# A change to a kernel

A Trainium2 kernel in raw Bass. Each change is traced through the code before it is run; then its result is given, and at the end why.

## The inputs

From the reference program:

~~~python
D_MODEL = 1024
BATCH = 1
SEQ = 512
DEPTH = 2
GRID_W = 64
CTX_LEN = 256
N_MIXERS = 2
D_FF = 4 * D_MODEL
N_MOD = 6
NORM_EPS = 1e-6
MLA_HEADS = 8
MLA_NOPE = 128
MLA_ROPE = 64
MLA_V = 128
MLA_Q_RANK = 384
MLA_KV_RANK = 256
ROPE_BASE = 10000.0
Q_BLOCK = 128
GLA_HEADS = 4
GLA_DK = D_MODEL // 2 // GLA_HEADS
GLA_DV = D_MODEL // GLA_HEADS
GLA_GATE_RANK = 16
GLA_TAU = 16.0
GLA_CHUNK = 64
N_MIXERS_2 = 4
DN_ALPHA = (2.0 * DEPTH) ** 0.25
DN_BETA = (8.0 * DEPTH) ** -0.25
LN_EPS = 1e-5
GDN_HEADS = 8
GDN_DK = D_MODEL // GDN_HEADS
GDN_DV = D_MODEL // GDN_HEADS
GDN_CONV = 4
GDN_CHUNK = 64
RET_HEADS = 4
RET_DK = D_MODEL // RET_HEADS
RET_DV = 2 * D_MODEL // RET_HEADS
RET_CHUNK = 128
RET_ROPE_BASE = 10000.0
GMLP_CHUNK = 128
GMLP_WIDTH = 2 * D_MODEL
GMLP_GROUPS = 8
SB_HEADS = 16
SB_DH = D_MODEL // SB_HEADS
SB_BLOCK = 128
FFN_HIDDEN = ((8 * D_MODEL // 3 + 255) // 256) * 256
FFN_CONV = 3
F32 = jnp.float32
_drawn_inputs = setup_inputs
def setup_inputs(seed=0):
    out = dict(first_inputs(seed))
    for name, value in second_inputs(seed + 1).items():
        if name != "x":
            out[name + "_2"] = value
    return out
def setup_inputs(seed=0):
    import zlib
    import numpy as np
    out = dict(_drawn_inputs(seed))
    spreads = {}
    factors = {'mla_g_q': 8.0,
     'mla_g_kv': 5.35,
     'gla_b_gate': 3.069,
     'gla_g_o': 51.139,
     'cond_b_2': 34.928,
     'ada_b_2': 4.539,
     'ffn_conv_b_2': 8.0,
     'gdn_norm_w_2': 21.352}
    for name, (base, spread) in spreads.items():
        noise = np.random.default_rng([zlib.crc32(name.encode()), seed]).standard_normal(out[name].shape)
        drawn = base * np.exp(spread * noise) if base else spread * noise
        out[name] = jnp.asarray(drawn.astype(out[name].dtype))
    for name, factor in factors.items():
        out[name] = (out[name] * factor).astype(out[name].dtype)
    return out
~~~

## The kernel

This version passes the check below. Parts that the changes do not touch are left out, as marked.

~~~python
import numpy as np
import concourse.bass as bass
from concourse import mybir
from contextlib import ExitStack
ACT = mybir.ActivationFunctionType
ALU = mybir.AluOpType
F32 = mybir.dt.float32
F32R = mybir.dt.float32r
U32 = mybir.dt.uint32
XY = mybir.AxisListType.XY
P = 128
D = 1024
DB = D // P
CTX, SEQ = 256, 512
T = CTX + SEQ
# ... lines 16 to 20 left out
MLA_H, NOPE, ROPE, Q_RANK, KV_RANK = 8, 128, 64, 384, 256
# ... lines 22 to 64 left out
MOD_SLOTS, MOD_Q = 4, 2
MOD_K = DB // MOD_Q
MOD_CHUNKS = 6 * DB
MOD_IT, MOD_UNIT = MOD_CHUNKS // 4, MOD_CHUNKS // 8
# ... lines 69 to 79 left out
class Steps:
    def __init__(self, eng, sem):
        self.eng, self.sem, self.n, self.it, self.per, self.local = eng, sem, 0, None, 0, 0
    def did(self, ins):
        ins.then_inc(self.sem, 1)
        if self.it is None:
            self.n += 1
        else:
            self.local += 1
    def settle(self):
        v = self.n if self.it is None else self.it * self.per + (self.n + self.local)
        self.eng.wait_ge(self.sem, v)
    def enter(self, it, per):
        self.it, self.per, self.local = it, per, 0
    def leave(self, iterations):
        assert self.local == self.per, (self.local, self.per)
        self.n, self.it = self.n + iterations * self.per, None
def first_and_second_block(nc, A, out):
    ctx = ExitStack()
    with ctx:
        def sb(name, shape, dt=F32):
            return ctx.enter_context(nc.sbuf_tensor(name, shape, dt))
        def sem(name):
            return ctx.enter_context(nc.semaphore(name))
        xT = sb("xT", [P, DB, T])
        base_tab = sb("base_tab", [P, 2 * P])
        ident, ones = base_tab[:, 0:P], base_tab[:, P:2 * P]
        tab = sb("tab", [P, 2048])
        cols = sb("cols", [P, VEC_TILES, P])
# ... lines 109 to 114 stand in the diff
        gate1 = sb("gate1", [P, DB, 2, GATE_RANK])
        gate2 = sb("gate2", [GATE_RANK, 2, P])
        w_ab = sb("w_ab", [P, DB, 16])
        a_dt = sb("a_dt", [GDN_H, 3])
        d_row = sb("d_row", [GDN_H, 2, SEQ])
        d_col = sb("d_col", [P, 5, LT, GDN_H])
        with ExitStack() as plain:
            def first(name, shape):
                return plain.enter_context(nc.sbuf_tensor(name, shape, F32))
            hT = first("hT", [P, DB, T])
            arena = first("arena", [P, FFB * T])
            wring = [first(f"wring{s}", [P, 4096]) for s in range(2)]
        x_lo = sb("x_lo", [P, DB, T], F32R)
        hid_hi, hid_lo = sb("hid_hi", [P, DB, T], F32R), sb("hid_lo", [P, DB, T], F32R)
        x_hi = sb("x_hi", [P, DB, T], F32R)
        sb("others", [P, DB, T])
        w_lo, w_hi = [None, None], [None, None]
        for s in range(2):
            w_lo[s], w_hi[s] = sb(f"w_lo{s}", [P, 2048], F32R), sb(f"w_hi{s}", [P, 2048], F32R)
# ... lines 134 to 151 left out
        y_mlp = carve(DB, T)
        relu = sq
# ... lines 154 to 156 left out
        gpad = carve(2, SEQ + 2)
# ... lines 158 to 231 left out
        mod_w = [a.rearrange("p (k n) -> p k n", k=MOD_K)
                 for a in (tab[:, 0:512], tab[:, 512:1024], tab[:, 1024:1536], rstd[:, 0:512])]
        mod_acc = tab[:, 1536:2048].rearrange("p (s v n) -> p s v n", s=2, v=2)
# ... lines 235 to 243 left out
        tab_in, rtab_in = sem("tab_in"), sem("rtab_in")
        gate2_in = sem("gate2_in")
        out_done = sem("out_done")
        w_loaded = [sem(f"w_loaded{s}") for s in range(2)]
# ... lines 248 to 254 stand in the diff
        dve_step, act_step = sem("dve_step"), sem("act_step")
        vec_turned, cols_ready = sem("vec_turned"), sem("cols_ready")
        x_turned, x_moved = sem("x_turned"), sem("x_moved")
        c_ready, e_ready = sem("c_ready"), sem("e_ready")
        ada_done, mod_ready = sem("ada_done"), sem("mod_ready")
# ... lines 260 to 262 left out
        x_ready = sem("x_ready")
        n_sq, n_used = sem("n_sq"), sem("n_used")
        n_std = sem("n_std")
        n_mul, h_ready = sem("n_mul"), sem("h_ready")
# ... lines 267 to 270 left out
        relu_free = sem("relu_free")
# ... lines 272 to 281 left out
        f_conv, f_silu = sem("f_conv"), sem("f_silu")
# ... lines 283 to 317 left out
        def vec(name, i, n):
            t, r, _ = VEC[name]
            return cols[:, t, r + i:r + i + n]
# ... lines 321 to 325 left out
        def piece(phase, it, i, by=1):
# ... lines 327 to 344 left out
        def _(sp):
            def slot_free(stage, it, j):
                g = GROUP0[stage] + j
                if g >= 2:
                    sp.wait_ge(w_used, g + it * GROUPS[stage])
                return g % 2
            def load(stage, it, j, src, k, n):
                s = slot_free(stage, it, j)
                dst = wring[s][:, 0:k * n].rearrange("p (k n) -> p k n", k=k)
                sp.dma_start(dst, src).then_inc(w_loaded[s], 16)
# ... lines 355 to 359 left out
            def in_columns(stage, w, n, k):
# ... lines 361 to 365 left out
                with sp.Fori(0, its) as it:
                    for j in range(2):
                        load(stage, it, j, wv[:, :, bass.ds(it * (2 * n) + j * n, n)], k, n)
            def mod_pieces(phase, it, i):
                for q in range(MOD_Q):
                    s = mod_slot(i, q)
                    sp.wait_ge(mod_used[s], piece(phase, it, i))
                    sp.dma_start(mod_w[s], aw[phase + 1][:, MOD_K * q:MOD_K * (q + 1), bass.ds(
                        it * (MOD_IT * P) + i * P, P)]).then_inc(mod_loaded[s], 16)
            def mlp(i):
                w1, w2 = blocks(A["mlp_w1"][i]), blocks(A["mlp_w2"][i])
                sp.wait_ge(n_mul, 16 + 16 * i)
                with sp.Fori(0, 4) as it:
                    for g in range(8):
                        if g < 4:
                            load(f"mlp{i}", it, g, w1[:, :, bass.ds(it * D + g * 256, 256)], DB, 256)
                        else:
                            load(f"mlp{i}", it, g, w2[:, bass.ds(it * DB, DB), (g - 4) * 256:(g - 3) * 256], DB, 256)
                        for u in range(2 * g - 2, 2 * g if g < 7 else 2 * g + 1):
                            if u in MOD_AFTER:
                                mod_pieces(i, it, MOD_AFTER[u])
            def down(stage, w, k, phase=None):
                wv = blocks(w)
                if phase is not None:
                    sp.wait_ge(n_mul, 40)
                with sp.Fori(0, 4) as it:
                    for j in range(2):
                        load(stage, it, j, wv[:, :, bass.ds(it * (2 * P) + j * P, P)], k, P)
                        for i in range(j * MOD_UNIT, (j + 1) * MOD_UNIT if phase is not None else 0):
                            mod_pieces(phase, it, i)
# ... lines 396 to 399 left out
            with sp.Fori(0, MLA_H // 2) as it:
# ... lines 401 to 410 left out
            with sp.Fori(0, GLA_H) as it:
                sp.wait_ge(acc_ready, UNIT0["gla_head"] - UNITS["gla_head"] + 2 + it * UNITS["gla_head"])
                sp.dma_start(gate2[:, :, :], w2[:, :, bass.ds(it * P, P)]).then_inc(gate2_in, 16)
# ... lines 414 to 418 left out
            sp.wait_ge(g_done, GLA_H + 1)
# ... lines 420 to 432 left out
            def ffn(i):
                up = blocks(A["ffn_up_2"][i])
# ... lines 435 to 437 left out
                if i == 0:
                    sp.wait_ge(d_done, GDN_H // 2 + 1)
# ... lines 440 to 451 left out
            for t in range(LT):
                sp.wait_ge(o_moved, t + 1)
                sp.dma_start(out[0, t * P:(t + 1) * P, :], o_tok[:, t, :]).then_inc(out_done, 16)
            sp.wait_ge(out_done, 16 * LT)
        @block.tensor
        def _(pe):
# ... lines 458 to 468 left out
            def block_ready(k, after):
                if after is not None:
                    pe.wait_ge(h_ready, after + k + 1)
# ... lines 472 to 525 left out
            def mod_sum(phase, it, i, nv):
                pe.wait_ge(mod_used[mod_slot(i, MOD_Q - 1)], piece(phase, it, i) + 1)
# ... lines 528 to 633 left out
            def out_proj(stage, x, n, nk, per):
                for j in range(8):
# ... lines 636 to 638 left out
                    linear(unit(stage, j), w, (j % per) * P, x, n, nk).then_inc(acc_ready, 1)
# ... lines 640 to 653 left out
            def mlp(i, n):
# ... lines 655 to 659 left out
                with pe.Fori(0, 4) as it:
                    for u in range(16):
# ... lines 662 to 664 left out
                        for k in range(DB):
                            if u == 0:
                                input_split(k, DB * i)
                            if u == 8:
                                pe.wait_ge(relu_free, it * DB + (4 * DB * i + k + 3))
# ... lines 670 to 676 left out
            pe.wait_ge(mod_ready, 2)
# ... lines 678 to 894 left out
            def ffn(i):
                up = f"ffn{i}_up"
# ... lines 897 to 976 left out
            pe.wait_ge(x_ready, 64)
# ... lines 978 to 985 left out
        def _(act):
            st = Steps(act, act_step)
            f = act.activation
            def squares(name, src, n, ready=None):
                _, b0, nb = NORMS[name]
                for b in range(nb):
                    if ready is not None:
# ... lines 993 to 996 left out
            def deviation(name, n, width, e=0):
                k, b0, nb = NORMS[name]
                act.wait_ge(n_used, b0 + nb)
                i, o = (sc[:, 0, :, 0:HALF], halves(rstd)) if n == T else (sc[:, 0, 0, 0:n], rstd[:, 0:n])
                st.did(f(o, i, ACT.Ln, scale=1.0 / width, bias=eps[:, e:e + 1]))
                st.settle()
                f(o, o, ACT.Exp, scale=-0.5).then_inc(n_std, 1)
            def high_input(n, b, h0):
                act.wait_ge(h_ready, h0 + b + 1)
                f(x_hi[:, b, 0:n], hT[:, b, T - n:T], ACT.Copy).then_inc(x_high, 1)
            def affine(l, q, n, mul0, split=False):
                for b in range(DB):
                    act.wait_ge(n_mul, mul0 + b + 1)
                    if n == T:
                        f(hT[:, b, 0:CTX], hT[:, b, 0:CTX], ACT.Identity, scale=dcol[:, l, q, b, 1:2],
                          bias=mod[:, l, 24 * (q // 2) + b, 1:2])
                    f(hT[:, b, CTX:T], hT[:, b, CTX:T], ACT.Identity, scale=dcol[:, l, q, b, 0:1],
# ... lines 1014 to 1026 stand in the diff
                    f(xT[:, b, CTX:T], xT[:, b, CTX:T], ACT.Identity, scale=col("ln_g_2", (2 * l + i) * DB + b),
                      bias=col("ln_b_2", (2 * l + i) * DB + b)).then_inc(x_ready, 1)
            def x_at(b0, seq=False):
                return lambda b: act.wait_ge(x_ready, b0 + b + 1)
# ... lines 1031 to 1047 left out
            f(cs[:, :, 0], vec("c", 0, DB), ACT.Silu)
            f(cs[:, :, 1], vec("c_ctx", 0, DB), ACT.Silu).then_inc(c_ready, 1)
            for b in range(DB):
                act.wait_ge(x_turned, b + 1)
                f(xT[:, b, :], flat(sc[:, b % 2])[:, 0:T], ACT.Copy).then_inc(x_moved, 1)
            act.wait_ge(relu_free, 2)
            act.wait_ge(x_moved, DB)
            squares("h0", lambda b: xT[:, b, :], T)
            deviation("h0", T, D)
            act.wait_ge(mod_ready, 1)
# ... lines 1058 to 1063 left out
            scale = (NOPE + ROPE) ** -0.5
            with act.Fori(0, MLA_H // 2) as it:
                for n in range(2 * QT):
                    act.wait_ge(p_max, it * 12 + n + 1)
                    if n % QT < 2:
                        i, o = sc[:, n % 2, 0, 0:CTX], prob[:, n % 2, 0:CTX]
                    else:
                        i, o = sc[:, n % 2, :, 0:HALF], halves(prob[:, n % 2, :])
                    f(o, i, ACT.Exp, bias=small[:, n % 2, 1:2], scale=scale,
                      accum_out=small[:, n % 2, 2:3]).then_inc(p_exp, 1)
            def high_weights(stage, it, j):
                s = loaded(act, stage, it, j)
                f(w_hi[s][:, :], wring[s][:, 0:2048], ACT.Copy).then_inc(w_high, 1)
            def mlp(i, n):
                S = f"mlp{i}"
                def quarter(it, final):
                    for u in range(16):
                        if u % 2 == 0 and u < 14:
                            high_weights(S, it, u // 2 + 1)
                        elif u == 14 and not final:
                            high_weights(S, it + 1, 0)
                        if u < 8:
                            finished(act, S, it, u)
                            act.wait_ge(relu_free, it * 8 + (32 * i + u + 1))
                            r = relu[:, u % 2, 0:n]
                            if n == T:
                                free(f(halves(r), unit(S, u)[:, :, 0:HALF], ACT.Relu), S, u)
                            else:
# ... lines 1092 to 1097 stand in the diff
            emptied(act, "mla_pair", MLA_H // 2 - 1, 33)
            for k in range(DB):
                last = f(cs[:, k, 2:3], cs[:, k, 2:3], ACT.Silu, bias=col("cond_b", k))
            last.then_inc(e_ready, 1)
            y_all = lambda b: hT[:, b, :]
            y_seq = lambda b: hT[:, b, CTX:T]
            x_all = lambda b: xT[:, b, :]
# ... lines 1105 to 1114 stand in the diff
            act.wait_ge(mod_summed, 2 + MOD_CHUNKS)
            deviation("y0m", T, D)
            const(tab[:, 0:1024], A["tab_gla"], tab_in)
            squares("h1", x_all, T, x_at(8))
            deviation("h1", T, D)
            act.wait_ge(mod_ready, 3)
            affine(1, 0, T, 16)
            S = "gla_head"
            with act.Fori(0, GLA_H) as it:
                st.enter(it, 5)
                for d in range(2):
                    emptied(act, S, it, d)
                    st.did(f(g_l, g_z[:, d, :], ACT.Abs))
                    st.settle()
                    st.did(f(g_l, g_l, ACT.Exp, scale=-1.0))
                    st.settle()
                    f(g_l, g_l, ACT.Ln, bias=1.0).then_inc(gl_ready, 1)
                    finished(act, S, it, 2 + d)
                    if d == 0:
                        free(f(g_q, unit(S, 2)[:, 0, :], ACT.Copy, scale=P ** -0.5), S, 2)
                    else:
                        free(f(halves(g_k), unit(S, 3)[:, :, 0:HALF], ACT.Copy), S, 3)
                    act.wait_ge(gG_ready, it * 2 + d + 1)
                    f(g_qt[:, d, :], g_G[:, CTX:T], ACT.Exp, scale=1 / 16)
                    f(g_kt[:, d, :], g_G[:, CTX:T], ACT.Exp, scale=-1 / 16)
                    f(g_ke[:, d, :], g_z[:, d, :], ACT.Exp, scale=1 / 16)
                    f(g_et[:, d, :], g_tot[:, d, :], ACT.Exp, scale=1 / 16).then_inc(gE_ready, 1)
                for d in range(2):
                    finished(act, S, it, 7 + d)
                    free(f(g_kEt[:, d, :], flat(unit(S, 7 + d))[:, 0:5 * P], ACT.Copy), S, 7 + d)
# ... lines 1145 to 1150 left out
                act.wait_ge(gss_ready, it * 1 + 1)
                st.did(f(rstd[:, 0:SEQ], sc[:, 1, 0, :], ACT.Ln, scale=1.0 / GLA_DV, bias=eps[:, 0:1]))
                st.settle()
                f(rstd[:, 0:SEQ], rstd[:, 0:SEQ], ACT.Exp, scale=-0.5).then_inc(gdev_ready, 1)
# ... lines 1155 to 1163 stand in the diff
            act.wait_ge(mod_summed, 2 + 2 * MOD_CHUNKS)
            deviation("y1m", SEQ, D)
            const(tab[:, 0:1664], A["tab_gdn"], tab_in)
            act.wait_ge(mod_ready, 4)
            modulate(2, 0, 24)
# ... lines 1169 to 1173 left out
            st.did(f(sq[0:GDN_H, 0, 0:SEQ], rstd[0:GDN_H, 0:SEQ], ACT.Abs))
            st.settle()
            st.did(f(sq[0:GDN_H, 0, 0:SEQ], sq[0:GDN_H, 0, 0:SEQ], ACT.Exp, scale=-1.0))
            st.settle()
            f(sq[0:GDN_H, 0, 0:SEQ], sq[0:GDN_H, 0, 0:SEQ], ACT.Ln, bias=1.0).then_inc(d_ga, 1)
# ... lines 1179 to 1183 left out
            with act.Fori(0, GDN_H // 2) as it:
                for j in range(3):
                    act.wait_ge(d_conv, it * 3 + max(2, j + 1))
                    if j < 2:
                        act.wait_ge(qk_ready, it * 2 + j + 1)
                        f(d_cp[:, j, :, 3:SEQ + 3], sc[:, j], ACT.Copy).then_inc(qk_moved, 1)
                    else:
                        finished(act, S, it, 0)
                        free(f(d_cp[:, 0, :, 3:SEQ + 3], unit(S, 0), ACT.Copy), S, 0)
# ... lines 1193 to 1196 left out
                for r, (x, y) in enumerate(((d_q, d_Y), (d_k, d_U))):
# ... lines 1198 to 1206 left out
                    free(f(y, unit(S, 4 + 2 * r), ACT.Ln, bias=eps[:, 0:1]), S, 4 + 2 * r)
                    emptied(act, S, it, 4 + 2 * r)
                    f(y, y, ACT.Exp, scale=-0.5).then_inc(d_len, 1)
# ... lines 1210 to 1215 left out
                for l in range(7):
                    finished(act, S, it, 11 + 3 * l)
                    free(f(d_Y, unit(S, 11 + 3 * l), ACT.Copy), S, 11 + 3 * l)
                for c in range(LT):
                    t, j = slice(c * P, (c + 1) * P), 31 + 4 * c
                    finished(act, S, it, j + 1)
                    free(f(d_vn, unit(S, j + 1)[:, :, 0:P], ACT.Copy), S, j + 1)
                    finished(act, S, it, j + 2)
                    free(f(d_o[:, :, t], unit(S, j + 2)[:, :, 0:P], ACT.Copy), S, j + 2)
                emptied(act, S, it, 45)
                f(sq[:, :, 0:SEQ], d_o, ACT.Square).then_inc(d_sq, 1)
                finished(act, S, it, 47)
# ... lines 1228 to 1237 stand in the diff
                    high_weights(up, it, 1)
                    finished(act, up, it, 0)
                    act.wait_ge(f_conv, it * 1 + (HIDB // 2 * i + i + 1))
                    free(f(gpad[:, :, 2:SEQ + 2], unit(up, 0), ACT.Copy), up, 0)
                    act.wait_ge(f_conv, it * 1 + (HIDB // 2 * i + i + 2))
                    f(gsilu, gconv, ACT.Silu).then_inc(f_silu, 1)
                    if not final:
                        high_weights(up, it + 1, 0)
# ... lines 1246 to 1259 stand in the diff
                free(f(r_raw[:, 0], unit(S, 0), ACT.Copy), S, 0)
                finished(act, S, it, 1)
                free(f(r_raw[:, 1], unit(S, 1), ACT.Copy, scale=1 / 16), S, 1)
                act.wait_ge(r_done, it * 1 + 1)
# ... lines 1264 to 1269 left out
                    else:
                        emptied(act, S, it, 10)
                    f(r_sqr[:, b, :], r_o[:, b, :], ACT.Square).then_inc(r_sq, 1)
                finished(act, S, it, 11)
# ... lines 1274 to 1284 stand in the diff
            tt, ts, stt, cp = dve.tensor_tensor, dve.tensor_scalar, dve.scalar_tensor_tensor, dve.tensor_copy
            MUL, ADD, SUB, MIN, MAX = ALU.mult, ALU.add, ALU.subtract, ALU.min, ALU.max
# ... lines 1287 to 1296 stand in the diff
                    st.did(tt(y[:, b], y[:, b], rstd[:, 0:n], MUL))
                st.settle()
                for b in range(DB):
                    if n == T:
                        stt(xT[:, b, 0:CTX], y[:, b, 0:CTX], dcol[:, l, q, b, 1:2], xT[:, b, 0:CTX], MUL, ADD)
                    stt(xT[:, b, CTX:T], y[:, b, n - SEQ:n], dcol[:, l, q, b, 0:1], xT[:, b, CTX:T],
                        MUL, ADD).then_inc(x_ready, 1)
            dve.memset(eps[:, 0:1], 1e-6).then_inc(relu_free, 1)
            dve.memset(eps[:, 1:2], 1e-5 / ALPHA ** 2).then_inc(relu_free, 1)
            dve.wait_ge(vec_turned, 1)
            for t in range(VEC_TILES):
                n = vec_rows[t]
                last = cp(cols[:, t, 0:n], flat(acc[:, 0])[:, t * P:t * P + n])
            last.then_inc(cols_ready, 1)
            dve.wait_ge(cols_ready, 1)
            def modulation(l, i0, i1, nv, src=None):
                if src is None:
                    src = mod_psum[:, MOD_AT:MOD_AT + 48 * nv].rearrange("p (i v) -> p i v", v=nv)
                o = src[:, i0 * DB:i1 * DB]
                for v in range(nv):
                    b = vec("ada_b" if l < 2 else "ada_b_2", 48 * (l % 2) + i0 * DB, (i1 - i0) * DB)
                    st.did(tt(mod[:, l, i0 * DB:i1 * DB, v], o[:, :, v], b, ADD))
                st.settle()
                for q, (m, plus) in enumerate(((1, 1.0), (2, 0.0), (4, 1.0), (5, 0.0))):
                    if not i0 <= m < i1:
                        continue
                    for v in range(nv):
                        src = mod[:, l, m * DB:(m + 1) * DB, v]
                        if l < 2:
                            last = stt(dcol[:, l, q, :, v], src, plus, vec("norm_g", (4 * l + q) * DB, DB), ADD, MUL)
# ... lines 1327 to 1332 stand in the diff
                    s = mod_slot(i, q)
                    dve.wait_ge(mod_loaded[s], piece(phase, it, i, 16))
                    for kk in range(MOD_K):
                        for j, v in enumerate(vs):
                            k = MOD_K * q + kk
                            a, w = mod_acc[:, i % 2, j, :], mod_w[s][:, kk, :]
                            if k == 0:
                                ins = ts(a, w, cs[:, k, v:v + 1], None, MUL)
                            else:
                                ins = stt(a, w, cs[:, k, v:v + 1], a, MUL, ADD)
                        if kk == MOD_K - 1:
                            ins.then_inc(mod_used[s], 1)
                            dve.wait_ge(mod_used[s], piece(phase, it, i) + 1)
                        else:
                            st.did(ins)
                            st.settle()
            normed("h0", T)
# ... lines 1350 to 1353 left out
            for j in range(5):
                finished(dve, "mla_in", 0, j)
                free(cp(halves(cq[:, j, :] if j < 3 else ckv[:, j - 3, :]), unit("mla_in", j)[:, :, 0:HALF]), "mla_in", j)
            finished(dve, "mla_in", 0, 5)
            free(cp(halves(kraw[0:64]), unit("mla_in", 5)[0:64, :, 0:HALF]), "mla_in", 5)
            finished(dve, "mla_rope", 0, 0)
            free(cp(halves(qraw), unit("mla_rope", 0)[:, :, 0:HALF]), "mla_rope", 0)
# ... lines 1361 to 1371 left out
            for name, x, nb, g in (("cq", cq, 3, "mla_g_q"), ("ckv", ckv, 2, "mla_g_kv")):
                deviation_of(name)
                for b in range(nb):
                    stt(x[:, b, :], x[:, b, :], col(g, b), rstd[:, :], MUL, MUL).then_inc(lat_ready, 1)
            S = "mla_pair"
            scale = (NOPE + ROPE) ** -0.5
            with dve.Fori(0, MLA_H // 2) as it:
# ... lines 1379 to 1395 left out
                tt(qr[:, CTX:T], qr[:, CTX:T], ktmp, ADD).then_inc(qrope_ready, 1)
                for n in range(2 * QT + 1):
                    e, t, s = n // QT, n % QT, n % 2
                    if n < 2 * QT:
# ... lines 1400 to 1403 left out
                        ts(small[:, s, 1:2], small[:, s, 0:1], -scale, None, MUL).then_inc(p_max, 1)
# ... lines 1405 to 1415 left out
                    if n:
                        m, u = n - 1, 11 + 2 * (n - 1)
                        finished(dve, S, it, u)
                        if m < 8:
                            cp(mod[:, 0, bass.ds(it * 8 + (2 * DB + m), 1), :], unit(S, u)[:, 1:2, 0:2])
                        elif m < 10:
                            cp(cs[:, bass.ds(it * 2 + (m - 8), 1), 2:3], unit(S, u)[:, 1:2, 0:1])
                        free(cp(attn[:, bass.ds(it * 2 + m // QT, 1), (m % QT) * P:(m % QT) * P + P],
# ... lines 1424 to 1426 left out
            modulation(0, 2, 6, 2, mod[:, 0])
            dve.wait_ge(mod_ready, 2)
            for s in range(MOD_SLOTS):
                dve.memset(mod_w[s % 3][:, s // 3, 0:1], 0.0).then_inc(mod_used[s], 1)
            for s in range(2):
                dve.memset(mod_acc[:, s, 0, 0:1], 0.0).then_inc(mod_summed, 1)
            def out_y(stage, n):
                for j in range(8):
                    finished(dve, stage, 0, j)
                    if n == T:
                        ins = cp(halves(hT[:, j, :]), unit(stage, j)[:, :, 0:HALF])
                    else:
                        ins = cp(hT[:, j, CTX:T], unit(stage, j)[:, 0, :])
                    free(ins, stage, j)
            def split_weights(stage, it, j):
                s = (GROUP0[stage] + j) % 2
                dve.wait_ge(w_high, SPLIT0[stage] + j + 1 + it * GROUPS[stage])
                tt(w_lo[s][:, :], wring[s][:, 0:2048], w_hi[s][:, :].bitcast(F32), SUB).then_inc(w_split, 1)
# ... lines 1445 to 1459 stand in the diff
                        if u % 2 == 0 and u < 14:
                            split_weights(S, it, u // 2 + 1)
# ... lines 1462 to 1472 stand in the diff
                                y = halves(y_mlp[:, u - 8, :])
                                ins = tt(y, y, unit(S, u)[:, :, 0:HALF], ADD)
                            else:
                                y = y_mlp[:, u - 8, 0:n]
                                ins = tt(y, y, unit(S, u)[:, 0, 0:n], ADD)
# ... lines 1478 to 1484 stand in the diff
                st.leave(3)
                quarter(3, True)
                dve.wait_ge(mod_summed, 2 + MOD_CHUNKS * (i + 1))
                modulation(i + 1, 0, 6, 2 - i)
# ... lines 1489 to 1495 stand in the diff
            for d in range(2):
                finished(dve, "gla_gate", 0, d)
                free(cp(halves(hgate[0:GATE_RANK, d, :]), unit("gla_gate", d)[0:GATE_RANK, :, 0:HALF]), "gla_gate", d)
            dve.memset(g_AT[:, :, :], 0.0).then_inc(g_done, 1)
# ... lines 1500 to 1503 left out
            with dve.Fori(0, GLA_H) as it:
                st.enter(it, 18)
                dve.wait_ge(g_done, it * 1 + 1)
                for d in range(2):
                    finished(dve, S, it, d)
                    free(ts(halves(g_z[:, d, :]), unit(S, d)[:, :, 0:HALF], dyncol("gla_b_gate", it * 1 + 4 * d), None, ADD), S, d)
                for d in range(2):
                    emptied(dve, S, it, d)
                    dve.wait_ge(gl_ready, it * 2 + d + 1)
                    st.did(stt(g_g, g_z[:, d, :], 0.0, g_l, MIN, SUB))
                    st.settle()
                    if d == 1:
                        dve.wait_ge(gE_ready, it * 2 + 1)
                    st.did(dve.tensor_tensor_scan(g_G, keep64, g_g, 0.0, MUL, ADD))
                    st.settle()
                    st.did(cp(g_tot[:, d, :], c64(g_G)[:, :, 63]))
                    if d == 1:
                        st.did(tt(g_g, g_G, g_g, SUB))
                        st.settle()
                        st.did(tt(c64(g_G), g_tot[:, 1, :].unsqueeze(2).to_broadcast([P, 12, 64]), c64(g_g), SUB))
                    st.settle()
                    tt(c64(g_z[:, d, :]), g_tot[:, d, :].unsqueeze(2).to_broadcast([P, 12, 64]), c64(g_G), SUB).then_inc(gG_ready, 1)
# ... lines 1526 to 1551 left out
                for d in range(2):
                    for i, t in enumerate(order[d]):
# ... lines 1554 to 1556 left out
                        if i == 0:
                            ins = cp(g_S[:, d, 0, :], p)
                        else:
                            ins = stt(g_S[:, d, i, :], g_S[:, d, i - 1, :], g_dec[:, d, t:t + 1], p, MUL, ADD)
# ... lines 1561 to 1565 left out
                        else:
                            st.did(ins)
# ... lines 1568 to 1570 left out
                            st.settle()
                for b in range(2):
                    finished(dve, S, it, 14 + b)
                    free(cp(g_o[:, b, :], unit(S, 14 + b)[:, 0, :]), S, 14 + b)
                dve.wait_ge(gdev_ready, it * 1 + 1)
                for b in range(2):
                    st.did(stt(g_o[:, b, :], g_o[:, b, :], col("gla_g_o", b), rstd[:, 0:SEQ], MUL, MUL))
                st.settle()
                tt(g_out[:, bass.ds(it * 2, 2), :], g_o, g_r, MUL).then_inc(g_done, 1)
# ... lines 1580 to 1586 stand in the diff
            dve.wait_ge(d_ga, 1)
            free(ts(rstd[0:GDN_H, 0:SEQ], unit("gdn_gate", 0)[0:GDN_H, 0, :], a_dt[:, 1:2], None, ADD), "gdn_gate", 0)
            dve.wait_ge(d_ga, 2)
            st.did(stt(rstd[0:GDN_H, 0:SEQ], rstd[0:GDN_H, 0:SEQ], 0.0, sq[0:GDN_H, 0, 0:SEQ], MAX, ADD))
            st.settle()
            st.did(ts(rstd[0:GDN_H, 0:SEQ], rstd[0:GDN_H, 0:SEQ], a_dt[:, 2:3], -1.0, MUL, MUL))
            st.settle()
            dve.wait_ge(tab_in, 48)
            dve.tensor_tensor_scan(d_row[:, 1, :], keep128[0:GDN_H, :], rstd[0:GDN_H, 0:SEQ], 0.0, MUL, ADD).then_inc(d_rows, 1)
# ... lines 1596 to 1598 left out
            cp(d_col[:, 0:2].rearrange("p r c h -> p (r c h)"), sc[:, 1, 0, 0:64]).then_inc(d_gc, 1)
# ... lines 1600 to 1602 left out
            cp(d_col[:, 4], gl)
            tt(d_col[:, 3], gl, d_col[:, 1], SUB).then_inc(d_glr, 1)
            dve.wait_ge(d_ga, 3)
            st.did(ts(d_col[:, 2], d_col[:, 2], -1.0, None, MUL))
            st.settle()
# ... lines 1608 to 1614 left out
            with dve.Fori(0, GDN_H // 2) as it:
# ... lines 1616 to 1661 left out
                cp(chunks(d_U), c8(ident)).then_inc(d_init, 1)
# ... lines 1663 to 1695 left out
                for c in range(LT):
                    t, j = slice(c * P, (c + 1) * P), 31 + 4 * c
                    finished(dve, S, it, j)
                    for e in range(2):
                        ins = stt(d_r[:, e, :], unit(S, j)[:, e, 0:P], colh(2, c, it, e), d_V[:, e, t], MUL, ADD)
                        if e:
                            free(ins, S, j)
                        else:
                            st.did(ins)
                    emptied(dve, S, it, j)
                    st.settle()
# ... lines 1707 to 1710 left out
                    for e in range(2):
                        ins = stt(d_S[:, e, :], d_S[:, e, :], colh(4, c, it, e), unit(S, j + 3)[:, e, 0:P], MUL, ADD)
                    free(ins, S, j + 3)
                    emptied(dve, S, it, j + 3)
                dve.wait_ge(d_len, it * 3 + 3)
                st.did(stt(d_o, d_o, col("gdn_norm_w", 0), d_Y, MUL, MUL))
# ... lines 1717 to 1723 stand in the diff
                        free(stt(xT[:, j, CTX:T], unit(stage, j)[:, 0, :], dcol[:, l, q, j, 0:1], xT[:, j, CTX:T], MUL, ADD), stage, j)
                    return
                with dve.Fori(0, 4) as it:
                    st.enter(it, MOD_IT * MOD_Q * (MOD_K - 1) if phase else 0)
                    for j in range(2):
                        if phase:
                            for c in range(j * MOD_UNIT, (j + 1) * MOD_UNIT):
                                mod_chunk(phase, it, c, (2,))
                        finished(dve, stage, it, j)
                        x = xT[:, bass.ds(it * 2 + j, 1), CTX:T]
                        free(stt(x, unit(stage, j)[:, 0:1, :], dcol[:, l, q, bass.ds(it * 2 + j, 1), 0], x, MUL, ADD), stage, j)
                st.leave(4)
                if phase:
# ... lines 1737 to 1754 stand in the diff
                    for tap in (2, 0, 1):
                        for b in range(2):
                            w = dyncol(f"conv_w{i}", it * 2 + (HIDB * tap + b))
                            s = gpad[:, b, tap:tap + SEQ]
                            if tap == 2:
                                ins = ts(gconv[:, b, :], s, w, dyncol("conv_b", it * 2 + (HIDB * i + b)), MUL, ADD)
                            else:
                                ins = stt(gconv[:, b, :], s, w, gconv[:, b, :], MUL, ADD)
                            if tap != 1:
                                st.did(ins)
                        if tap != 1:
                            st.settle()
                    ins.then_inc(f_conv, 1)
                    if not last:
                        split_weights(up, it + 1, 0)
                    dve.wait_ge(f_silu, it * 1 + (HIDB // 2 * i + 1))
                    finished(dve, up, it, 1)
                    free(tt(hid2[:, bass.ds(it * 2, 2), :], gsilu, unit(up, 1), MUL), up, 1)
                with dve.Fori(0, HIDB // 2 - 1) as it:
                    st.enter(it, 2 * 2)
# ... lines 1775 to 1784 stand in the diff
            tcos, tsin = r_tab[:, 0, :], r_tab[:, 1, :]
            S = "ret_head"
            with dve.Fori(0, RET_H) as it:
                st.enter(it, 9)
                for i in range(2):
# ... lines 1790 to 1792 left out
                    st.did(tt(r_tmp[:, 0, :], b, tsin, MUL))
                    st.did(tt(r_tmp[:, 1, :], b, tcos, MUL))
                    st.did(tt(oa, a, tcos, MUL))
                    st.did(tt(ob, a, tsin, MUL))
                    st.settle()
                    tt(oa, oa, r_tmp[:, 0, :], SUB)
                    tt(ob, ob, r_tmp[:, 1, :], ADD).then_inc(r_rotd, 1)
                    dve.wait_ge(r_rotd, it * 2 + i + 1)
                for j in range(2):
                    finished(dve, S, it, 2 + j)
                    free(cp(r_v[:, 2 * j:2 * j + 2, :], unit(S, 2 + j)), S, 2 + j)
# ... lines 1804 to 1811 left out
                for j in range(2):
                    finished(dve, S, it, 8 + j)
                    free(cp(r_o[:, 2 * j:2 * j + 2, :], unit(S, 8 + j)), S, 8 + j)
# ... lines 1815 to 1817 left out
                for b in range(4):
                    ins = stt(r_o[:, b, :], unit(S, 10)[:, 0, :], -1.0 / RET_DV, r_o[:, b, :], MUL, ADD)
                    if b < 3:
                        ins.then_inc(r_cent, 1)
                    else:
                        free(ins, S, 10)
                dve.wait_ge(r_dev, it * 1 + 1)
                st.did(tt(r_o, r_o, rstd[:, 0:SEQ].unsqueeze(1).to_broadcast([P, 4, SEQ]), MUL))
# ... lines 1826 to 1835 stand in the diff
                cp(o_tok[:, t, :], flat(sc[:, t % 2])).then_inc(o_moved, 1)
def tables():
    f = np.float32
    eye = np.eye(P, dtype=f)
# ... lines 1840 to 1876 left out
def kernel(**inputs):
# ... lines 1878 to 1885 left out
    for name, a in given.items():
        arrays[f"in_{name}"] = a
        A[name] = nc.dram_tensor(f"in_{name}", a.shape, _mybir.dt.from_np(a.dtype), kind="ExternalInput").ap()
# ... lines 1889 to 1892 left out
~~~

## The check

Each version is built for the chip and then run in the instruction-level simulator with its race detector on. The run must end, and the outputs must be finite and agree with the reference within bounds. A version can fail by a data race, a semaphore race, a deadlock, NaN or inf, wrong values, a read of memory that it has not written, or a refusal by the build. The simulator fills memory that was never written with NaN and refuses most reads of bytes that still belong to an earlier tile.

## Change 1, to the kernel above

~~~diff
--- before.py
+++ after.py
@@ -109,6 +109,7 @@
         cs = sb("cs", [P, DB, 3])
         mod = sb("mod", [P, 4, 48, 2])
         dcol = sb("dcol", [P, 4, 4, DB, 2])
+        ln_col = sb("ln_col", [P, 3, 2, DB])
         eps = sb("eps", [P, 2])
         sq = sb("sq", [P, 2, T])
         rstd = sb("rstd", [P, T])
@@ -248,7 +249,8 @@
         w_high = sem("w_high")
         w_split = sem("w_split")
         x_high, x_split = sem("x_high"), sem("x_split")
-        hid_square = sem("hid_square")
+        hid_square, hid_high = sem("hid_square"), sem("hid_high")
+        ln_cols = sem("ln_cols")
         w_used = sem("w_used")
         acc_ready = sem("acc_ready")
         acc_free = [sem(f"acc_free{s}") for s in range(2)]
@@ -1014,13 +1016,18 @@
                       bias=mod[:, l, 24 * (q // 2) + b, 0:1]).then_inc(h_ready, 1)
                     if split:
                         high_input(n, b, mul0)
-            def modulate(l, q, x0, split=False):
+            def modulate(l, q, x0):
                 for b in range(DB):
                     act.wait_ge(x_ready, x0 + b + 1)
                     f(hT[:, b, CTX:T], xT[:, b, CTX:T], ACT.Identity, scale=dcol[:, l, q, b, 0:1],
                       bias=mod[:, l, 24 * (q // 2) + b, 0:1]).then_inc(h_ready, 1)
+            def modulate_normed(i, mul0, h0, split):
+                for b in range(DB):
+                    act.wait_ge(n_mul, mul0 + b + 1)
+                    f(hT[:, b, CTX:T], xT[:, b, CTX:T], ACT.Identity, scale=ln_col[:, i, 0, b:b + 1],
+                      bias=ln_col[:, i, 1, b:b + 1]).then_inc(h_ready, 1)
                     if split:
-                        high_input(SEQ, b, x0 + DB)
+                        high_input(SEQ, b, h0)
             def layer_norm_out(l, i, mul0):
                 for b in range(DB):
                     act.wait_ge(n_mul, mul0 + b + 1)
@@ -1092,6 +1099,8 @@
                                 free(f(r, unit(S, u)[:, 0, 0:n], ACT.Relu), S, u)
                             emptied(act, S, it, u)
                             f(r, r, ACT.Square).then_inc(hid_square, 1)
+                            act.wait_ge(hid_square, it * 8 + (32 * i + u + 1))
+                            f(hid_hi[:, u, 0:n], r, ACT.Copy).then_inc(hid_high, 1)
                 with act.Fori(0, 3) as it:
                     quarter(it, False)
                 quarter(3, True)
@@ -1105,10 +1114,10 @@
             x_seq = lambda b: xT[:, b, CTX:T]
             squares("y0", y_all, T, y_at("mla_out"))
             deviation("y0", T, D)
+            high_weights("mlp0", 0, 0)
             squares("h0m", x_all, T, x_at(0))
             deviation("h0m", T, D)
             act.wait_ge(mod_ready, 2)
-            high_weights("mlp0", 0, 0)
             affine(0, 2, T, 8, True)
             mlp(0, T)
             squares("y0m", lambda b: y_mlp[:, b, :], T, lambda b: emptied(act, "mlp0", 3, 8 + b))
@@ -1155,9 +1164,9 @@
             st.leave(GLA_H)
             squares("y1", y_seq, SEQ, y_at("gla_out"))
             deviation("y1", SEQ, D)
+            high_weights("mlp1", 0, 0)
             squares("h1m", x_seq, SEQ, x_at(16))
             deviation("h1m", SEQ, D)
-            high_weights("mlp1", 0, 0)
             affine(1, 2, SEQ, 24, True)
             mlp(1, SEQ)
             squares("y1m", lambda b: y_mlp[:, b, 0:SEQ], SEQ, lambda b: emptied(act, "mlp1", 3, 8 + b))
@@ -1228,10 +1237,9 @@
                 free(f(d_Y, unit(S, 47), ACT.Ln, scale=1.0 / P, bias=eps[:, 0:1]), S, 47)
                 emptied(act, S, it, 47)
                 f(d_Y, d_Y, ACT.Exp, scale=-0.5).then_inc(d_len, 1)
-            def layer_norm(stage, name, l, i, x0, mul0):
+            def layer_norm(name, x0):
                 squares(name, x_seq, SEQ, lambda b: act.wait_ge(n_cent, x0 - 32 + b + 1))
                 deviation(name, SEQ, D, 1)
-                layer_norm_out(l, i, mul0)
             def ffn(i):
                 up = f"ffn{i}_up"
                 def pair(it, final):
@@ -1246,14 +1254,17 @@
                 with act.Fori(0, HIDB // 2 - 1) as it:
                     pair(it, False)
                 pair(HIDB // 2 - 1, True)
-            layer_norm("gdn_out", "ln0", 0, 0, 32, 32)
             high_weights("ffn0_up", 0, 0)
-            modulate(2, 2, 32, True)
+            layer_norm("ln0", 32)
+            act.wait_ge(ln_cols, 1)
+            modulate_normed(0, 32, 40, True)
+            layer_norm_out(0, 0, 32)
             ffn(0)
-            layer_norm("ffn0_down", "ln0f", 0, 1, 40, 40)
+            layer_norm("ln0f", 40)
             const(r_tab[:, :, :], A["tab_ret"].rearrange("p (a n) -> p a n", a=6), rtab_in)
-            act.wait_ge(mod_ready, 5)
-            modulate(3, 0, 40)
+            act.wait_ge(ln_cols, 2)
+            modulate_normed(1, 40, 48, False)
+            layer_norm_out(0, 1, 40)
             S = "ret_head"
             with act.Fori(0, RET_H) as it:
                 finished(act, S, it, 0)
@@ -1274,11 +1285,13 @@
                 free(f(rstd[:, 0:SEQ], unit(S, 11)[:, 0, :], ACT.Ln, scale=1.0 / RET_DV, bias=eps[:, 0:1]), S, 11)
                 emptied(act, S, it, 11)
                 f(rstd[:, 0:SEQ], rstd[:, 0:SEQ], ACT.Exp, scale=-0.5).then_inc(r_dev, 1)
-            layer_norm("ret_out", "ln1", 1, 0, 48, 48)
             high_weights("ffn1_up", 0, 0)
-            modulate(3, 2, 48, True)
+            layer_norm("ln1", 48)
+            modulate_normed(2, 48, 56, True)
+            layer_norm_out(1, 0, 48)
             ffn(1)
-            layer_norm("ffn1_down", "ln1f", 1, 1, 56, 56)
+            layer_norm("ln1f", 56)
+            layer_norm_out(1, 1, 56)
         @block.vector
         def _(dve):
             st = Steps(dve, dve_step)
@@ -1287,10 +1300,17 @@
             def deviation_of(name):
                 k, _, _ = NORMS[name]
                 dve.wait_ge(n_std, k + 1)
-            def normed(name, n):
+            def over_deviation(out, n, x0=None):
+                for b in range(DB):
+                    tt(out[:, b, T - n:T], xT[:, b, T - n:T], rstd[:, 0:n], MUL).then_inc(n_mul, 1)
+                    if x0 is not None and b >= 2:
+                        low_input(n, b - 2, x0)
+                if x0 is not None:
+                    low_input(n, DB - 2, x0)
+                    low_input(n, DB - 1, x0)
+            def normed(name, n, x0=None):
                 deviation_of(name)
-                for b in range(DB):
-                    tt(hT[:, b, T - n:T], xT[:, b, T - n:T], rstd[:, 0:n], MUL).then_inc(n_mul, 1)
+                over_deviation(hT, n, x0)
             def residual(name, n, l, q, y):
                 deviation_of(name)
                 for b in range(DB):
@@ -1327,6 +1347,17 @@
                         else:
                             last = ts(dcol[:, l, q, :, v], src, 1.0, 1.0 if plus else 1.0 / ALPHA, ADD, MUL)
                 last.then_inc(mod_ready, 1)
+                norms = {2: [(0, 2)], 3: [(1, 0), (2, 2)]}.get(l, [])
+                for i, q in norms:
+                    dve.wait_ge(mod_ready, l + 2)
+                    g, b = (vec(name, i * DB, DB) for name in ("ln_g_2", "ln_b_2"))
+                    st.did(tt(ln_col[:, i, 0, :], g, dcol[:, l, q, :, 0], MUL))
+                    st.did(tt(ln_col[:, i, 1, :], b, dcol[:, l, q, :, 0], MUL))
+                    st.settle()
+                    st.did(tt(ln_col[:, i, 1, :], ln_col[:, i, 1, :], mod[:, l, 12 * q:12 * q + DB, 0], ADD))
+                    st.settle()
+                if norms:
+                    dve.memset(mod_acc[:, 0, 0, 0:1], 0.0).then_inc(ln_cols, 1)
             def mod_chunk(phase, it, i, vs):
                 dve.wait_ge(mod_summed, MOD_CHUNKS * phase + i + 1 + it * MOD_IT)
                 for q in range(MOD_Q):
@@ -1445,15 +1476,8 @@
             def low_input(n, b, x0):
                 dve.wait_ge(x_high, x0 + b + 1)
                 tt(x_lo[:, b, T - n:T], hT[:, b, T - n:T], x_hi[:, b, 0:n].bitcast(F32), SUB).then_inc(x_split, 1)
-            def split_input(n, x0):
-                for b in range(DB):
-                    low_input(n, b, x0)
             def mlp(i, n):
                 S = f"mlp{i}"
-                split_weights(S, 0, 0)
-                split_input(n, DB * i)
-                st.did(dve.memset(y_mlp[:, :, 0:n], 0.0))
-                st.settle()
                 dve.wait_ge(e_ready, 1)
                 def quarter(it, last):
                     for u in range(16):
@@ -1462,11 +1486,9 @@
                         elif u == 14 and not last:
                             split_weights(S, it + 1, 0)
                         if u < 8:
-                            dve.wait_ge(hid_square, it * 8 + (32 * i + u + 1))
-                            h, hi, lo = relu[:, u % 2, 0:n], hid_hi[:, u, 0:n], hid_lo[:, u, 0:n]
-                            st.did(cp(hi, h))
-                            st.settle()
-                            tt(lo, h, hi.bitcast(F32), SUB).then_inc(relu_free, 1)
+                            dve.wait_ge(hid_high, it * 8 + (32 * i + u + 1))
+                            tt(hid_lo[:, u, 0:n], relu[:, u % 2, 0:n], hid_hi[:, u, 0:n].bitcast(F32),
+                               SUB).then_inc(relu_free, 1)
                         else:
                             finished(dve, S, it, u)
                             if n == T:
@@ -1478,7 +1500,7 @@
                             free(ins, S, u)
                         if u in MOD_AFTER:
                             mod_chunk(i, it, MOD_AFTER[u], ((0, 1), (2,))[i])
-                per = 8 + MOD_IT * MOD_Q * (MOD_K - 1)
+                per = MOD_IT * MOD_Q * (MOD_K - 1)
                 with dve.Fori(0, 3) as it:
                     st.enter(it, per)
                     quarter(it, False)
@@ -1489,7 +1511,9 @@
                 dve.wait_ge(mod_ready, 3 + i)
             out_y("mla_out", T)
             residual("y0", T, 0, 1, hT)
-            normed("h0m", T)
+            dve.memset(y_mlp[:, :, :], 0.0)
+            split_weights("mlp0", 0, 0)
+            normed("h0m", T, 0)
             mlp(0, T)
             residual("y0m", T, 0, 3, y_mlp)
             normed("h1", T)
@@ -1580,7 +1604,9 @@
             st.leave(GLA_H)
             out_y("gla_out", SEQ)
             residual("y1", SEQ, 1, 1, hT[:, :, CTX:T])
-            normed("h1m", SEQ)
+            dve.memset(y_mlp[:, :, 0:SEQ], 0.0)
+            split_weights("mlp1", 0, 0)
+            normed("h1m", SEQ, DB)
             mlp(1, SEQ)
             residual("y1m", SEQ, 1, 3, y_mlp[:, :, 0:SEQ])
             finished(dve, "gdn_gate", 0, 0)
@@ -1717,7 +1743,8 @@
                 st.settle()
                 tt(d_out[:, bass.ds(it * 2, 2), :], d_o, d_z, MUL).then_inc(d_done, 1)
             st.leave(GDN_H // 2)
-            def add_residual(stage, l, q, loop, phase=None):
+            def add_residual(stage, l, q, loop, x0, phase=None):
+                dve.wait_ge(x_ready, x0)
                 if not loop:
                     for j in range(8):
                         finished(dve, stage, 0, j)
@@ -1737,18 +1764,14 @@
                     dve.wait_ge(mod_summed, 2 + MOD_CHUNKS * (phase + 1))
                     modulation(phase + 1, 0, 6, 1)
                     dve.wait_ge(mod_ready, 3 + phase)
-            def layer_norm(name, i):
+            def layer_norm(name, i, x0=None):
                 dve.wait_ge(n_mean, i + 1)
                 for b in range(DB):
                     stt(xT[:, b, CTX:T], sc[:, 0, 1, :], -1.0 / D, xT[:, b, CTX:T], MUL, ADD).then_inc(n_cent, 1)
                 deviation_of(name)
-                for b in range(DB):
-                    tt(xT[:, b, CTX:T], xT[:, b, CTX:T], rstd[:, 0:SEQ], MUL).then_inc(n_mul, 1)
+                over_deviation(xT, SEQ, x0)
             def ffn(i):
                 up = f"ffn{i}_up"
-                split_weights(up, 0, 0)
-                dve.memset(gpad[:, :, 0:2], 0.0).then_inc(f_conv, 1)
-                split_input(SEQ, DB * (2 + i))
                 def pair(it, last):
                     split_weights(up, it, 1)
                     emptied(dve, up, it, 0)
@@ -1775,10 +1798,12 @@
                     pair(it, False)
                 st.leave(HIDB // 2 - 1)
                 pair(HIDB // 2 - 1, True)
-            add_residual("gdn_out", 2, 1, False)
-            layer_norm("ln0", 0)
+            add_residual("gdn_out", 2, 1, False, 32)
+            split_weights("ffn0_up", 0, 0)
+            dve.memset(gpad[:, :, 0:2], 0.0).then_inc(f_conv, 1)
+            layer_norm("ln0", 0, DB * 2)
             ffn(0)
-            add_residual("ffn0_down", 2, 3, True, 2)
+            add_residual("ffn0_down", 2, 3, True, 40, 2)
             layer_norm("ln0f", 1)
             dve.memset(gpad[:, :, 0:2], 0.0).then_inc(r_done, 1)
             dve.wait_ge(rtab_in, 16)
@@ -1826,10 +1851,12 @@
                 st.settle()
                 tt(r_out[:, bass.ds(it * 4, 4), :], r_o, r_gate, MUL).then_inc(r_done, 1)
             st.leave(RET_H)
-            add_residual("ret_out", 3, 1, False)
-            layer_norm("ln1", 2)
+            add_residual("ret_out", 3, 1, False, 48)
+            split_weights("ffn1_up", 0, 0)
+            dve.memset(gpad[:, :, 0:2], 0.0).then_inc(f_conv, 1)
+            layer_norm("ln1", 2, DB * 3)
             ffn(1)
-            add_residual("ffn1_down", 3, 3, True)
+            add_residual("ffn1_down", 3, 3, True, 56)
             layer_norm("ln1f", 3)
             for t in range(LT):
                 dve.wait_ge(o_turned, t + 1)
~~~

### Trace

1. Hunks in order.
- 109: new `ln_col` [P,3,2,DB], 48 fp32 per partition.
- 248: new semaphores `hid_high` and `ln_cols`.
- 1014: `modulate` loses its split. New `modulate_normed` reads xT and `ln_col` and writes hT.
- 1092: ACT now writes `hid_hi`.
- 1105 and 1155: ACT's `high_weights("mlp0", 0, 0)` and `high_weights("mlp1", 0, 0)` move ahead of the `squares` and `deviation` of h0m and h1m.
- 1228, 1246, 1274: ACT's layer norms are split into a norm, `modulate_normed` and `layer_norm_out`. `high_weights` of the ffn stages moves first.
- 1287: DVE's `over_deviation` interleaves `low_input` two blocks behind.
- 1327: `modulation` fills `ln_col`, then does a memset into `mod_acc` that increments `ln_cols`.
- 1445 to 1478: DVE's mlp loses its prologue and the `hid_hi` copy. `per` drops by 8.
- 1489 and 1580: the `y_mlp` memset and `split_weights` come before `normed("h0m", T, 0)` and `normed("h1m", SEQ, DB)`.
- 1717 to 1826: `add_residual` gains a wait on `x_ready`. The ffn prologues move before `layer_norm`.
- SP and PE code have no hunk.

2. `ln_col` space: 192 bytes per partition. The total cannot be formed from the printed lines, and the growth is small.

3. `hid_hi` on ACT. Square increments `hid_square`. ACT waits for `it * 8 + (32 * i + u + 1)`, which at i=0, it=0, u=0 is 1 and at it=3, u=7 is 32, exactly the squares issued. The Copy then increments `hid_high`, and DVE waits for the same number before subtracting. Could the copy overwrite data that PE still reads from the previous quarter? ACT's `finished(act, S, it, u)` comes first. PE issues unit u of quarter `it` after units 8 to 15 of quarter it-1, and the Trainium skill's TensorE page says matmuls complete in program order. The relu slot is guarded: `relu_free` starts at 2 from the eps memsets, so the wait for u+1 requires the subtraction of u-2. This hunk holds.

4. `per` in the mlp. The removed `st.did(cp(hi, h))` ran eight times per quarter. The remaining steps are `MOD_K - 1` per q per chunk, which is `MOD_IT * MOD_Q * (MOD_K - 1)`. `leave` compares equal.

5. The moved prologue of mlp0, by engine, in program order.
- DVE: `out_y("mla_out", T)`, `residual("y0", ...)`, the memset, `split_weights("mlp0", 0, 0)`, then `normed("h0m", T, 0)`.
- ACT: the squares and deviation of y0, `high_weights("mlp0", 0, 0)`, then `squares("h0m", ...)`, `deviation("h0m", ...)`, and later `affine(0, 2, T, 8, True)`.
- `split_weights` does `dve.wait_ge(w_high, SPLIT0[stage] + j + 1 + ...)`. The only printed increment of `w_high` is in ACT's `high_weights`.
- `high_weights` begins with `s = loaded(act, stage, it, j)`, which is left out. It names the slot whose load signals `w_loaded[s]`, and it must hold until mlp0's group 0 has arrived.

6. Question: who loads group 0 of mlp0, and when? SP's `mlp(i)` is printed whole:
`sp.wait_ge(n_mul, 16 + 16 * i)` comes before `with sp.Fori(0, 4) as it:`, and the g=0 load, `load(f"mlp{i}", it, g, w1[...], DB, 256)`, is inside the loop. So for i=0 no mlp0 weight leaves HBM until `n_mul` is 16.

7. What is `n_mul` at that moment? It is incremented only in `over_deviation`, once per b, 8 per normalisation. `normed("h0", T)` gives 1 to 8. `affine(0, 2, T, 8, True)` waits for 8+b+1, so h0m owns 9 to 16. As a cross-check, `affine(1, 0, T, 16)` gives h1 17 to 24, `affine(1, 2, SEQ, 24)` gives h1m 25 to 32, and the first layer norm starts from 32. `residual` uses `st.did`, not `n_mul`, and cq and ckv use `lat_ready`. So before `normed("h0m")` the value is 8, and 16 needs its eighth block.

8. The chain closes on itself. SP waits for `n_mul` 16. DVE can raise it only in `normed("h0m")`, after `split_weights("mlp0", 0, 0)`, which waits for `w_high`. ACT raises `w_high` only after group 0 is loaded, and that load sits behind SP's wait.
In the earlier order `split_weights` came inside `mlp`, after `normed("h0m")`, and ACT's conversion came after `deviation("h0m")`, so SP's wait could be met. There is a second knot: with ACT stuck in `high_weights`, `squares("h0m")` never runs, so `deviation_of("h0m")` could not be met either.
Could an earlier increment stand in? `w_loaded[s]` counts loads per slot, and `w_high` is counted through `SPLIT0`. Mlp0's own count needs mlp0's own load. The cycle does not depend on timing.

9. Mlp1 has the same shape. SP waits for `n_mul` 32, reached only by `normed("h1m")`, while `split_weights("mlp1", 0, 0)` precedes it. It would stop there too if reached.

10. The ffn prologues. SP's ffn for i=0 waits on `d_done`, which is raised in the head loop, so `split_weights("ffn0_up", 0, 0)` before `layer_norm` shows no such cycle. Some of SP's ffn lines are left out. `down` with a phase waits for `n_mul` 40, reached by ln0's layer norm before `add_residual("ffn0_down", ...)`, so that is clear.

11. The `y_mlp` memset has no semaphore. The next reader is DVE's `tt(y, y, unit, ADD)` at u=8, behind `finished`, which follows PE work that follows DVE's later `relu_free` increments. Earlier tenants of the arena were read by PE for mla_out, and `out_y` has waited for all eight units. That place is ordered.

12. `add_residual`'s `x_ready` waits are 32, 40, 48 and 56. y0, y0m, y1 and y1m give 32, and each `layer_norm_out` adds 8, so the counts are met.

13. `ln_cols`: the two increments, from l=2 and l=3, match ACT's waits for 1 and 2. The memset writes `mod_acc[:, 0, 0, 0:1]`, which is tab column 1536. ACT issues `const(tab[:, 0:1664], A["tab_gdn"], tab_in)` after `mod_summed` and `deviation("y1m")`, and neither printed line waits for DVE's memset after the second mlp. Nothing printed orders the two writes of column 1536, so a data race is possible there. `const`'s body is left out. It lies well after mlp0.

14. Weighing. The cycle of steps 5 to 8 is on every schedule and comes in the first block's mlp. The possible race of step 13 and the repeat in mlp1 are met only later. The forecast is a deadlock: DVE held on `w_high`, ACT on mlp0's first load, SP on `n_mul` 16.

Verdict before the run: it deadlocks (chance of passing: 3 in 100).

### Result

The version deadlocked.

~~~text
DeadlockException: Deadlock detected!
simulate(): machine quiescent with 53 timeline(s) still parked — deadlock:
  core 0 I-12234: parked on SemWait { wait: SyncWait { sync_type: semaphore, id: 96, ant_name: Some("barrier_Pool_Activation_PE_DVE_SP_gather"), wait_mode: sem_ge_imm, wait_value: Some(4), wait_reg: None }, receive_overhead_ns: 8 }
  core 0 I-127: parked on SemWait { wait: SyncWait { sync_type: semaphore, id: 144, ant_name: Some("n_mul"), wait_mode: sem_ge_imm, wait_value: Some(16), wait_reg: None }, receive_overhead_ns: 0 }
  core 0 I-1964: parked on SemWait { wait: SyncWait { sync_type: semaphore, id: 141, ant_name: Some("n_sq"), wait_mode: sem_ge_imm, wait_value: Some(22), wait_reg: None }, receive_overhead_ns: 29 }
[cut]
~~~

## Trying a fix

Steps 5 to 8 found it, and step 9 its repeat: SP is parked on n_mul at 16. ACT's parked wait on n_sq at 22 is likely PE's; the message is cut. The gate need only guard mod_pieces, whose last slot is rstd. Step 13's write into tab is mended too.

~~~diff
--- before.py
+++ after.py
@@ -377,5 +377,4 @@
             def mlp(i):
                 w1, w2 = blocks(A["mlp_w1"][i]), blocks(A["mlp_w2"][i])
-                sp.wait_ge(n_mul, 16 + 16 * i)
                 with sp.Fori(0, 4) as it:
                     for g in range(8):
@@ -384,4 +383,6 @@
                         else:
                             load(f"mlp{i}", it, g, w2[:, bass.ds(it * DB, DB), (g - 4) * 256:(g - 3) * 256], DB, 256)
+                        if g == 0:
+                            sp.wait_ge(n_mul, 16 + 16 * i)
                         for u in range(2 * g - 2, 2 * g if g < 7 else 2 * g + 1):
                             if u in MOD_AFTER:
@@ -1355,8 +1356,10 @@
                     st.did(tt(ln_col[:, i, 1, :], b, dcol[:, l, q, :, 0], MUL))
                     st.settle()
-                    st.did(tt(ln_col[:, i, 1, :], ln_col[:, i, 1, :], mod[:, l, 12 * q:12 * q + DB, 0], ADD))
-                    st.settle()
+                    last = tt(ln_col[:, i, 1, :], ln_col[:, i, 1, :], mod[:, l, 12 * q:12 * q + DB, 0], ADD)
+                    if i != norms[-1][0]:
+                        st.did(last)
+                        st.settle()
                 if norms:
-                    dve.memset(mod_acc[:, 0, 0, 0:1], 0.0).then_inc(ln_cols, 1)
+                    last.then_inc(ln_cols, 1)
             def mod_chunk(phase, it, i, vs):
                 dve.wait_ge(mod_summed, MOD_CHUNKS * phase + i + 1 + it * MOD_IT)
~~~

Inside `mlp`, group 0 now needs only its w_used wait, so ACT and DVE can reach the normalisation that raises n_mul to 16, and to 32 in mlp1. The wait still precedes every mod_pieces, so rstd stays guarded. ln_cols now rides on the last addition into ln_col, and nothing writes tab beside const. The risks are left-out users of wring, the unprinted lines of SP's ffn, and another race behind the deadlock. A pass is more likely than not. Chance of passing: 75 in 100.

The patched version passed the check.

The run confirms that the printed deadlock is gone; the patched version was not run on a chip. The patch cures it, keeping the change's early conversions. Group 1's load still waits for `n_mul`; the wait could follow that load. The `ln_cols` hunk was not tested alone.

Three phrases are wrong. "ACT's parked wait": the message names no engine. "precedes every mod_pieces" fits `mlp`; `down` has its own wait at 40. "nothing writes tab beside const": `mod_pieces` and `mod_chunk` do, at other times.

## Why change 1 failed

The rule comes from the code: no wait may need an increment that lies behind it. In the passing kernel the same SP wait was met, because `split_weights` followed `normed("h0m", T)` and `high_weights` followed `deviation("h0m", T, D)`. The skill's hang page names unsatisfiable semaphore waits, so a chip would hang too (not run).

The trace in hindsight. Steps 5 to 8 decided it and hold.

Step 5 rests on the left-out body of `loaded`. Step 10 rests on left-out ffn lines: the printed head loop raises `d_done` by four, and the fifth increment is unseen. Step 11 rests on unseen `carve` lines.

Step 13's possible race on column 1536 was never reached in the failing run, so the runs do not settle it. The patched version does not have it: the memset into `mod_acc` is gone, and the last `tt` into `ln_col` of each such `modulation` call raises `ln_cols`, twice in all.

To carry over. When a weight conversion is moved ahead of a normalisation, check the DMA queue's wait in front of that weight's load: if it needs increments that now come after the conversion, such as the normalisation's own, the move closes a cycle.
